# Earlier scheduling of the layer-0 modulation blocks (adaln columns 4 to 9) through the ab mixer, on the Vector, Scalar and Tensor queues, with matching PSUM bank order

A Trainium2 kernel in raw Bass, reviewed for correctness before it was run.

## The reference

~~~python
import jax, jax.numpy as jnp
from jax import lax
import numpy as np
D_MODEL = 1024
BATCH = 1
SEQ = 256
DEPTH = 2
GRID_W = 64
CTX_LEN = 256
EPS = 1e-6
ROPE_THETA = 10000.0
Q_BLOCK = 128
N_MOD = 6
CHUNK = 128
A_GROUPS = 4
A_WIDTH = 512
A_HEAD = A_WIDTH // A_GROUPS
B_WIDTH = 512
POOL_WINDOWS = (2, 4, 8, 16)
B_GROUP = B_WIDTH // len(POOL_WINDOWS)
AB_IN = 2 * A_WIDTH + B_WIDTH
AB_OUT = A_WIDTH + B_WIDTH
HEAD_DIM = 64
C_HEADS = 8
C_KV_HEADS = 2
C_Q = C_HEADS * HEAD_DIM
C_KV = C_KV_HEADS * HEAD_DIM
D_HEADS = 8
D_NOPE = 64
D_ROPE = 32
D_V = 64
Q_RANK = 384
KV_RANK = 256
OFF_KC = C_Q
OFF_VC = OFF_KC + C_KV
OFF_CQ = OFF_VC + C_KV
OFF_CKV = OFF_CQ + Q_RANK
OFF_KR = OFF_CKV + KV_RANK
CD_IN = OFF_KR + D_ROPE
CD_OUT = C_HEADS * HEAD_DIM + D_HEADS * D_V
D_FF = 2816
N_EXPERTS = 8
TOP_K = 2
D_FF_EXPERT = 2816
kernel_name = "hybrid_diffusion_prefix_trunk"
def rmsnorm(x, gain=None):
    xf = x.astype(jnp.float32)
    y = xf * lax.rsqrt(jnp.mean(xf * xf, axis=-1, keepdims=True) + EPS)
    if gain is not None:
        y = y * gain.astype(jnp.float32)
    return y.astype(x.dtype)
def modulate(x, shift, scale):
    return rmsnorm(x) * (1 + scale) + shift
def adaln(cvec, w, b):
    m = jax.nn.silu(cvec) @ w + b
    return tuple(jnp.split(m[:, None, :], N_MOD, axis=-1))
def axial_rope(length, rot_dim):
    rows = length // GRID_W
    row = jnp.repeat(jnp.arange(rows), GRID_W).astype(jnp.float32)
    col = jnp.tile(jnp.arange(GRID_W), rows).astype(jnp.float32)
    axis_dim = rot_dim // 2
    inv = ROPE_THETA ** (-jnp.arange(0, axis_dim, 2, dtype=jnp.float32) / axis_dim)
    ang = jnp.concatenate([row[:, None] * inv, col[:, None] * inv], axis=-1)
    return jnp.cos(ang), jnp.sin(ang)
def apply_rope(x, cos, sin):
    half = x.shape[-1] // 2
    shape = (1, x.shape[1]) + (1,) * (x.ndim - 3) + (half,)
    c = cos.reshape(shape).astype(x.dtype)
    s = sin.reshape(shape).astype(x.dtype)
    x1, x2 = x[..., :half], x[..., half:]
    return jnp.concatenate([x1 * c - x2 * s, x1 * s + x2 * c], axis=-1)
def block_attention(q, k, v, scale):
    b, lq, hkv, g, dk = q.shape
    nb = lq // Q_BLOCK
    qb = q.reshape(b, nb, Q_BLOCK, hkv, g, dk).transpose(1, 0, 2, 3, 4, 5)
    def one_block(qblk):
        s = jnp.einsum('bqhgd,bkhd->bhgqk', qblk, k, preferred_element_type=jnp.float32) * scale
        p = jax.nn.softmax(s, axis=-1).astype(v.dtype)
        return jnp.einsum('bhgqk,bkhd->bqhgd', p, v)
    o = lax.map(one_block, qb)
    return o.transpose(1, 0, 2, 3, 4, 5).reshape(b, lq, -1)
def chunk_gmlp(a, v_gain, w_s, b_s):
    u, v = a[..., :A_WIDTH], a[..., A_WIDTH:]
    v = rmsnorm(v, v_gain)
    b, l, _ = v.shape
    vc = v.reshape(b, l // CHUNK, CHUNK, A_GROUPS, A_HEAD)
    s = jnp.einsum('gpq,bcqgd->bcpgd', w_s, vc) + b_s.T[:, :, None]
    return u * s.reshape(b, l, A_WIDTH)
def multiscale_pool(z, w_pool, scale):
    b, l, _ = z.shape
    zf = z.astype(jnp.float32)
    cs = jnp.concatenate([jnp.zeros((b, 1, B_WIDTH), jnp.float32), jnp.cumsum(zf, axis=1)], axis=1)
    pos = jnp.arange(l)
    outs = []
    for g, w in enumerate(POOL_WINDOWS):
        lo = jnp.clip(pos - w // 2, 0, l)
        hi = jnp.clip(pos - w // 2 + w, 0, l)
        sl = slice(g * B_GROUP, (g + 1) * B_GROUP)
        csg = cs[..., sl]
        mean = (jnp.take(csg, hi, axis=1) - jnp.take(csg, lo, axis=1)) / (hi - lo).astype(jnp.float32)[None, :, None]
        outs.append((mean - zf[..., sl]).astype(z.dtype))
    pooled = jnp.stack(outs, axis=2)
    y = jnp.einsum('blgi,gio->blgo', pooled, w_pool).reshape(b, l, B_WIDTH)
    return y * scale
def ab_mixer(h, w_in, v_gain, w_s, b_s, w_pool, p_scale, w_out):
    z = h @ w_in
    ya = chunk_gmlp(jax.nn.gelu(z[..., :2 * A_WIDTH], approximate=False), v_gain, w_s, b_s)
    yb = multiscale_pool(z[..., 2 * A_WIDTH:], w_pool, p_scale)
    return jnp.concatenate([ya, yb], axis=-1) @ w_out
def cd_queries(z, q_gain, cq_gain, w_uq, rope_c, rope_d):
    b, l, _ = z.shape
    qc = rmsnorm(z[..., :OFF_KC].reshape(b, l, C_HEADS, HEAD_DIM), q_gain)
    qd = (rmsnorm(z[..., OFF_CQ:OFF_CKV], cq_gain) @ w_uq).reshape(b, l, D_HEADS, D_NOPE + D_ROPE)
    q_nope, q_rope = qd[..., :D_NOPE], qd[..., D_NOPE:]
    if rope_c is not None:
        qc = apply_rope(qc, *rope_c)
        q_rope = apply_rope(q_rope, *rope_d)
    qc = qc.reshape(b, l, C_KV_HEADS, C_HEADS // C_KV_HEADS, HEAD_DIM)
    qd = jnp.concatenate([q_nope, q_rope], axis=-1)[:, :, :, None, :]
    return qc, qd
def cd_keys(z, k_gain, ckv_gain, w_ukv, rope_c, rope_d):
    b, l, _ = z.shape
    kc = rmsnorm(z[..., OFF_KC:OFF_VC].reshape(b, l, C_KV_HEADS, HEAD_DIM), k_gain)
    vc = z[..., OFF_VC:OFF_CQ].reshape(b, l, C_KV_HEADS, HEAD_DIM)
    kv = (rmsnorm(z[..., OFF_CKV:OFF_KR], ckv_gain) @ w_ukv).reshape(b, l, D_HEADS, D_NOPE + D_V)
    kr = z[..., OFF_KR:][:, :, None, :]
    if rope_c is not None:
        kc = apply_rope(kc, *rope_c)
        kr = apply_rope(kr, *rope_d)
    kd = jnp.concatenate([kv[..., :D_NOPE], jnp.broadcast_to(kr, (b, l, D_HEADS, D_ROPE))], axis=-1)
    vd = kv[..., D_NOPE:]
    return kc, vc, kd, vd
def cd_attend(qc, qd, kc, vc, kd, vd, w_out):
    oc = block_attention(qc, kc, vc, HEAD_DIM ** -0.5)
    od = block_attention(qd, kd, vd, (D_NOPE + D_ROPE) ** -0.5)
    return jnp.concatenate([oc, od], axis=-1) @ w_out
def swiglu(h, w_gate, w_up, w_down):
    return (jax.nn.silu(h @ w_gate) * (h @ w_up)) @ w_down
def moe_swiglu(h, router, w_gate, w_up, w_down):
    b, l, d = h.shape
    hf = h.reshape(-1, d)
    logits = (hf @ router).astype(jnp.float32)
    top_v, top_i = lax.top_k(logits, TOP_K)
    top_w = jax.nn.softmax(top_v, axis=-1)
    gates = jnp.sum(jax.nn.one_hot(top_i, N_EXPERTS, dtype=jnp.float32) * top_w[..., None], axis=1).astype(h.dtype)
    y = jnp.zeros_like(hf)
    for e in range(N_EXPERTS):
        y = y + gates[:, e:e + 1] * swiglu(hf, w_gate[e], w_up[e], w_down[e])
    return y.reshape(b, l, d)
def setup_inputs(seed: int = 0) -> dict:
    key = jax.random.key(seed)
    ks = iter(jax.random.split(key, 32))
    n_even = (DEPTH + 1) // 2
    n_odd = DEPTH // 2
    D = D_MODEL
    def nrm(shape, scale):
        return scale * jax.random.normal(next(ks), shape, jnp.float32)
    def gain(shape):
        return 1.0 + 0.1 * jax.random.normal(next(ks), shape, jnp.float32)
    return {
        "x": nrm((BATCH, SEQ, D), 1.0),
        "c": nrm((BATCH, D), 1.0),
        "ctx": nrm((BATCH, CTX_LEN, D), 1.0),
        "c_ctx": nrm((D,), 1.0),
        "ada_w": nrm((DEPTH, D, N_MOD * D), D ** -0.5),
        "ada_b": nrm((DEPTH, N_MOD * D), 0.02),
        "ab_w_in": nrm((n_even, D, AB_IN), D ** -0.5),
        "a_v_gain": gain((n_even, A_WIDTH)),
        "a_w_s": nrm((n_even, A_GROUPS, CHUNK, CHUNK), CHUNK ** -0.5),
        "a_b_s": gain((n_even, A_GROUPS, CHUNK)),
        "b_w_pool": nrm((n_even, len(POOL_WINDOWS), B_GROUP, B_GROUP), B_GROUP ** -0.5),
        "b_scale": gain((n_even, B_WIDTH)),
        "ab_w_out": nrm((n_even, AB_OUT, D), AB_OUT ** -0.5),
        "ffn_w_gate": nrm((n_even, D, D_FF), D ** -0.5),
        "ffn_w_up": nrm((n_even, D, D_FF), D ** -0.5),
        "ffn_w_down": nrm((n_even, D_FF, D), D_FF ** -0.5),
        "cd_w_in": nrm((n_odd, D, CD_IN), D ** -0.5),
        "c_q_gain": gain((n_odd, HEAD_DIM)),
        "c_k_gain": gain((n_odd, HEAD_DIM)),
        "d_cq_gain": gain((n_odd, Q_RANK)),
        "d_ckv_gain": gain((n_odd, KV_RANK)),
        "d_w_uq": nrm((n_odd, Q_RANK, D_HEADS * (D_NOPE + D_ROPE)), Q_RANK ** -0.5),
        "d_w_ukv": nrm((n_odd, KV_RANK, D_HEADS * (D_NOPE + D_V)), KV_RANK ** -0.5),
        "cd_w_out": nrm((n_odd, CD_OUT, D), CD_OUT ** -0.5),
        "moe_router": nrm((n_odd, D, N_EXPERTS), D ** -0.5),
        "moe_w_gate": nrm((n_odd, N_EXPERTS, D, D_FF_EXPERT), D ** -0.5),
        "moe_w_up": nrm((n_odd, N_EXPERTS, D, D_FF_EXPERT), D ** -0.5),
        "moe_w_down": nrm((n_odd, N_EXPERTS, D_FF_EXPERT, D), D_FF_EXPERT ** -0.5),
        "final_gain": gain((D,)),
    }
def reference(x, c, ctx, c_ctx, ada_w, ada_b, ab_w_in, a_v_gain, a_w_s, a_b_s, b_w_pool, b_scale, ab_w_out,
              ffn_w_gate, ffn_w_up, ffn_w_down, cd_w_in, c_q_gain, c_k_gain, d_cq_gain, d_ckv_gain, d_w_uq,
              d_w_ukv, cd_w_out, moe_router, moe_w_gate, moe_w_up, moe_w_down, final_gain):
    seq = x.shape[1]
    rope_c = axial_rope(seq, HEAD_DIM)
    rope_d = axial_rope(seq, D_ROPE)
    t = ctx
    ctx_len = ctx.shape[1]
    def cat(a, b):
        return jnp.concatenate([a, b], axis=1)
    for layer in range(DEPTH):
        last = layer == DEPTH - 1
        odd = layer % 2 == 1
        i = layer // 2
        sh1, sc1, g1, sh2, sc2, g2 = adaln(c, ada_w[layer], ada_b[layer])
        if odd or not last:
            tsh1, tsc1, tg1, tsh2, tsc2, tg2 = adaln(c_ctx[None, :], ada_w[layer], ada_b[layer])
            ht = modulate(t, tsh1, tsc1)
        hx = modulate(x, sh1, sc1)
        if not odd:
            ab = (ab_w_in[i], a_v_gain[i], a_w_s[i], a_b_s[i], b_w_pool[i], b_scale[i], ab_w_out[i])
            mx = ab_mixer(hx, *ab)
            if not last:
                mt = ab_mixer(ht, *ab)
        else:
            zx = hx @ cd_w_in[i]
            zt = ht @ cd_w_in[i]
            qcx, qdx = cd_queries(zx, c_q_gain[i], d_cq_gain[i], d_w_uq[i], rope_c, rope_d)
            kcx, vcx, kdx, vdx = cd_keys(zx, c_k_gain[i], d_ckv_gain[i], d_w_ukv[i], rope_c, rope_d)
            kct, vct, kdt, vdt = cd_keys(zt, c_k_gain[i], d_ckv_gain[i], d_w_ukv[i], None, None)
            mx = cd_attend(qcx, qdx, cat(kct, kcx), cat(vct, vcx), cat(kdt, kdx), cat(vdt, vdx), cd_w_out[i])
            if not last:
                qct, qdt = cd_queries(zt, c_q_gain[i], d_cq_gain[i], d_w_uq[i], None, None)
                mt = cd_attend(qct, qdt, kct, vct, kdt, vdt, cd_w_out[i])
        x = x + g1 * mx
        if not last:
            t = t + tg1 * mt
        hx2 = modulate(x, sh2, sc2)
        h2 = hx2 if last else cat(modulate(t, tsh2, tsc2), hx2)
        if odd:
            f = moe_swiglu(h2, moe_router[i], moe_w_gate[i], moe_w_up[i], moe_w_down[i])
        else:
            f = swiglu(h2, ffn_w_gate[i], ffn_w_up[i], ffn_w_down[i])
        if last:
            x = x + g2 * f
        else:
            t = t + tg2 * f[:, :ctx_len]
            x = x + g2 * f[:, ctx_len:]
    return rmsnorm(x, final_gain)
_drawn_inputs = setup_inputs
def setup_inputs(seed=0):
    import zlib
    import numpy as np
    out = dict(_drawn_inputs(seed))
    spreads = {}
    factors = {'c_q_gain': 8.0, 'c_k_gain': 7.016, 'd_cq_gain': 3.794}
    for name, (base, spread) in spreads.items():
        noise = np.random.default_rng([zlib.crc32(name.encode()), seed]).standard_normal(out[name].shape)
        drawn = base * np.exp(spread * noise) if base else spread * noise
        out[name] = __import__('jax').numpy.asarray(drawn.astype(out[name].dtype))
    for name, factor in factors.items():
        out[name] = (out[name] * factor).astype(out[name].dtype)
    return out
~~~

## The kernel before

This version passed the check below.

Parts that the change does not touch are left out, as marked.

~~~python
from contextlib import ExitStack
import numpy as np
import concourse.bass as bass
from concourse import mybir
F32 = mybir.dt.float32
F32R = mybir.dt.float32r
I32 = mybir.dt.int32
U32 = mybir.dt.uint32
ALU = mybir.AluOpType
ACT = mybir.ActivationFunctionType
AX = mybir.AxisListType.X
P = 128
D = 1024
KD = D // P
SEQ = 256
NT = 4
EPS = 1e-6
GRID_W = 64
ROPE_THETA = 10000.0
AW = 512
POOL_WINDOWS = (2, 4, 8, 16)
FF = 2816
NE = 8
SLOTS = 128
FEW = SLOTS // 2
CAPS = (SEQ, SLOTS, SLOTS, SLOTS, FEW, FEW, FEW, FEW)
LIGHT = range(1, NE)
OVER = 3
CHUNKS = FF // 256
HEAVY_POINTS = [(w, s) for w in range(4, NE) for s in (5, 9, 13, 17, 20, 23, 27, 31)]
HEAVY_BEFORE = {(1, 0): [("hg", 0), ("hu", 0)], (1, 3): [("hd", 0)]}
HEAVY_BEFORE.update({at: [(kind, n)] for at, (n, kind) in zip(HEAVY_POINTS, [(n, k) for n in range(1, CHUNKS) for k in ("hg", "hu", "hd")])})
GATE_BLOCKS = (4, 5, 10, 11)
KIND = {0: 0, 1: 1, 3: 2, 4: 3}
CD_TILES = [range(4) if j in (2, 4, 5) else range(2, 4) for j in range(6)]
ZT0 = {2: 0, 4: 256, 5: 512}
CQ0, CKV0, KR0, CDIN = 768, 1152, 1408, 1440
RAW, SPL = 6, 3
SLAB = 2048
FFI = FF // 256
FIRST_SLABS = [("ada0", (cb, h)) for cb in range(4) for h in range(2)]
MIX_STEPS = [[(4, 0)], [(4, 1), (5, 0)], [(5, 1)], [(6, 0), (6, 1)], [(7, 0)], [(7, 1)]]
MIX_SLABS = []
for j_ in range(6):
    MIX_SLABS += [("ab_in", j_)] + [("ada0", key) for key in MIX_STEPS[j_]]
for h_ in range(2):
    MIX_SLABS += [("ab_out", (h_, q)) for q in range(2)] + [("ada0", (8 + h_, q)) for q in range(2)]
FFN_BLOCKS = [[]] + [[(0, 10)], [(0, 11)], [(1, 0)], [(1, 1)], [(1, 2)], [(1, 3)], [(1, 6), (1, 7)], [(1, 8), (1, 9)],
                     [(1, 4), (1, 5)], [(1, 10), (1, 11)]]
DIRECT = [(0, cb) for cb in range(4, 10)] + [block for step in FFN_BLOCKS for block in step]
def is_direct(stage, key):
    return stage == "ada1" or stage == "ada0" and key[0] >= 4
def ffn_order():
    order = [("ffn0", "g"), ("ffn0", "u"), ("ffn1", "g")]
# ... lines 55 to 63 left out
    for w in LIGHT:
        for s in range(33):
            order += HEAVY_BEFORE.get((w, s), []) + [(w, s)]
    return order
def slab_order():
    return ([(stage, 1, [key]) for stage, key in FIRST_SLABS + MIX_SLABS + ffn_order()] +
            [("cd_in", 1, list(range(6))), ("uq", 1, [0, 1]), ("ukv", 1, [0]),
             ("cd_out", 1, [(h, q) for h in range(2) for q in range(2)])] +
            [("moe", 1, moe_slabs()), ("over", OVER, [(0, s) for s in range(33)])])
def bank_order():
    out = []
    out.append(("start", 1, [("cT", 0)]))
    for cb in range(4):
        out.append(("ada0", 1, [(("m", cb), 5 + cb % 2, (cb, 1)), (("col", cb), 7)]))
    out.append(("ada0", 1, [(("bc", cb, who), 5 + who) for cb in (4, 5) for who in range(2)]))
    out.append(("norm0", 1, [(k, k % 5) for k in range(8)]))
    out.append(("wsT", 1, [("wsT", 4)]))
    out.append(("ab_in", 1, [((j, t), (4 * j + t) % 5) + ((j,) if t == 3 else ()) for j in range(6) for t in range(NT)]))
    out.append(("ab_s", 1, [(t, t) for t in range(NT)]))
    out.append(("ab_pool", 1, [(g, 4 + g) for g in range(4)]))
    out.append(("ab_ya", 1, [(g, g) for g in range(4)]))
    out.append(("ab_yb", 1, [(g, 4 + g) for g in range(4)]))
    for h in range(2):
        out.append(("ab_out", 1, [((h, t), (4 * h + t) % 5) + (((h, 1),) if t == 3 else ()) for t in range(NT)]))
        out.append(("ada0", 1, [(("col", cb), 7 - cb % 2) for cb in (6 + 2 * h, 7 + 2 * h)]))
    out.append(("norm1", 1, [(k, k % 5) for k in range(8)]))
    for i in range(FFI):
        out.append((f"ffn{i}", 1, [(("g", 0), 0), (("g", 1), 1, "g"), (("u", 0), 2), (("u", 1), 3, "u")]))
    for i in range(FFI):
        out.append((f"down{i}", 1, [(o, 4 + o % 4) + (("d",) if o == 7 else ()) for o in range(8)]))
        step = i + 1 if i < FFI - 2 else FFI - 1
        for n, (layer, cb) in enumerate(FFN_BLOCKS[step] if i != FFI - 2 else []):
            if cb in GATE_BLOCKS:
                out.append((f"ada{layer}", 1, [(("bc", cb, who), 4 + n + who) for who in range(2 - layer)]))
            else:
                out.append((f"ada{layer}", 1, [(("col", cb), 4 + n)]))
    out.append(("norm2", 1, [(k, k) for k in range(8)]))
    uses = [(j, t) for j in range(6) for t in range(NT) if t >= 2 or j in (2, 4, 5)]
    out.append(("cd_in", 1, [(u, n % 8) + ((u[0],) if u[1] == 3 else ()) for n, u in enumerate(uses)]))
    out.append(("cq", 1, [(b, b) for b in range(3)]))
    out.append(("ckv", 1, [(b, 4 + b) for b in range(2)]))
    out.append(("uq", 1, [((h, a), 2 * h + a) + ((h,) if a else ()) for h in range(2) for a in range(2)]))
    out.append(("ukv", 1, [((t, h), (4 + 2 * t + h) % 8) + ((0,) if (t, h) == (3, 1) else ()) for t in range(NT) for h in range(2)]))
# ... lines 107 to 174 left out
def shape_tables():
# ... lines 176 to 184 left out
    t["k_slot"] = np.tile(np.stack([np.arange(SLOTS), np.arange(SLOTS) % FEW]).astype(f) + f(1), (P, 1, 1))
    t["k_expert"] = np.tile(np.stack([np.arange(NE), np.array(CAPS), NE - np.arange(NE)]).astype(f), (P, 1, 1))
    t["k_pair"] = np.tile(np.eye(FEW, dtype=f), (2, 1))
# ... lines 188 to 196 left out
    cols = np.tile(np.arange(GRID_W), SEQ // GRID_W).astype(f)
# ... lines 198 to 213 left out
def build(nc, a, out):
    slabs, splits_made, directs_made, landed, held = {}, 0, 0, [0] * RAW, []
    for stage, times, keys in slab_order():
# ... lines 217 to 220 left out
        for i, key in enumerate(keys):
            direct = is_direct(stage, key)
            number = directs_made + len(made) if direct else splits_made + i
            made += [("direct" if direct else "split", number)]
            seat = len(held) + i - depth
            freed = None if seat < 0 else ("split", number - depth) if times > 1 else (held + made)[seat]
            slabs[stage, key] = (number, len(keys), slots[i], landed[slots[i]] + slots[:i].count(slots[i]), slots.count(slots[i]),
                                 freed)
        assert len({kind for kind, _ in made}) == 1
        if made[0][0] == "direct":
            directs_made += len(keys)
        else:
# ... lines 233 to 248 left out
    with ExitStack() as ctx:
        def sem(name):
            return ctx.enter_context(nc.semaphore(name))
        def sb(name, shape, dt=F32, into=None):
            return (into or ctx).enter_context(nc.sbuf_tensor(name, shape, dt))
# ... lines 254 to 256 left out
        X = sb("X", [P, NT, D])
# ... lines 258 to 270 left out
        bs_col, bscale_col, cq_gain, ckv_gain = pcols[:, 0:4], pcols[:, 4:8], pcols[:, 8:11], pcols[:, 11:13]
        ssq = sb("ssq", [P, NT, 12])
        rstd = sb("rstd", [P, NT, 12])
        root = sb("root", [P, NT, 12])
        rowmax = sb("rowmax", [P, 2, 32])
        rowsum = sb("rowsum", [P, 2, 32])
# ... lines 277 to 279 left out
        ps = [ctx.enter_context(nc.psum_tensor(f"bank{i}", [P, 512], F32)) for i in range(8)]
# ... lines 281 to 284 left out
        free0 = ExitStack()
        u = sb("u", [P, NT, AW], into=free0)
        v = sb("v", [P, NT, AW], into=free0)
        zp = sb("zp", [P, NT, AW], into=free0)
        vgain = sb("vgain", [P, AW], into=free0)
        band = sb("band", [P, 4, 2, 144], into=free0)
        wsT = sb("wsT", [P, 4, P], into=free0)
        wpool = sb("wpool", [P, 4, P], into=free0)
        vsq = zp[:, 2, :]
        htmpA = zp[:, 0:2, :]
        ws = zp[:, 3, :].rearrange("p (g q) -> p g q", g=4)
# ... lines 296 to 338 left out
        PT = sb("PT", [P, 2, 2, P], F32R, zone4)
# ... lines 340 to 470 left out
        NORM_TILES = [range(4), range(4), range(4), range(2, 4)]
# ... lines 472 to 483 left out
        COMPRESSED = [("cq", b_, 256, b_) for b_ in range(3)] + [("ckv", b_, 512, 4 + b_) for b_ in range(2)]
        def slab_size(stage, key):
            return {"uq": 3 * 384, "cd_in": 8 * min(256, CDIN - 256 * key) if stage == "cd_in" else 0}.get(stage, SLAB)
        def mod_rows(cb):
            return (zp if cb in (2, 3) else mrow)[0:5, cb % 2, :]
        LAST_SLABS = [("cd_out", (h, q)) for h in range(2) for q in range(2)]
        def unit(i):
# ... lines 491 to 509 left out
        ES = expert_slabs(0)
        MOE = moe_slabs()
# ... lines 512 to 520 left out
        def _(sp):
# ... lines 522 to 542 left out
            for stage, key in FIRST_SLABS + MIX_SLABS:
                if stage == "ab_in":
                    load(sp, stage, key, columns(a["ab_w_in"][0], slice(0, 8), 256 * key, 256 * key + 256))
                elif stage == "ab_out":
                    h, q = key
                    load(sp, stage, key, columns(a["ab_w_out"][0], slice(4 * q, 4 * q + 4), 512 * h, 512 * h + 512))
# ... lines 549 to 599 left out
        def _(act):
# ... lines 601 to 610 left out
            nc.scalar.activation(C4[:, :, 0:2], cs[:].rearrange("p (w k) -> p k w", w=2), ACT.Copy).then_inc(c_hi, 1)
            def gate(layer, cb):
                st = f"ada{layer}"
                for who in range(2 - layer):
# ... lines 615 to 617 left out
            def roots(i, ready=None):
                tiles = NORM_TILES[i]
                for t in tiles:
                    if ready:
                        act.wait_ge(ready, len(tiles) + t - tiles[0] + 1)
                    nc.scalar.activation(xn_all(i, t), xt(i, t), ACT.Square, accum_out=ssq[:, t, 0:1]).then_inc(sumsq[i], 1)
                act.wait_ge(meansq[i], 1)
                nc.scalar.activation(root[:, tiles[0]:4, 0:1], rstd[:, tiles[0]:4, 0:1], ACT.Sqrt).then_inc(rooted[i], 1)
            def norm(i, layer, kinds):
                ht = norm_scratch(i)[1]
                for cb in range(3 * kinds, 3 * kinds + 4):
                    await_emptied(act, f"ada{layer}", ("col", cb))
                for k in range(8):
                    b = full(act, f"norm{i}", k)
# ... lines 632 to 640 left out
                    emptied(ins, f"norm{i}", k)
            splits("ada0", *[(cb, h) for cb in range(2) for h in range(2)])
            splits("ada0", (2, 0), (2, 1))
            act.wait_ge(x_in, 32)
            roots(0)
            splits("ada0", (3, 0), (3, 1))
            for dst, src in ((ws, a["a_w_s"][0].rearrange("g p q -> p g q")),
                             (wpool[:], a["b_w_pool"][0].rearrange("g i o -> i g o")),
                             (band[:], a["k_band"]), (vgain[:], a["a_v_gain"][0].partition_broadcast(P))):
                act.dma_start(dst, src).then_inc(ab_consts, 16)
            for dst, src in ((ropec[:], a["k_ropec"]), (roped[:], a["k_roped"]),
                             (q_gain[:], a["c_q_gain"][0].partition_broadcast(P)),
                             (k_gain[:], a["c_k_gain"][0].partition_broadcast(P))):
                act.dma_start(dst, src).then_inc(l1_in, 16)
            await_emptied(act, "start", "cT")
            splits("ab_in", 0)
            norm(0, 0, 0)
            splits("ab_in", 1)
            for j in range(6):
                if j < 4:
                    splits("ab_in", j + 2)
                else:
                    splits("ab_out", (0, j - 4))
                if j in (3, 4):
                    gate(0, 1 + j)
                if j < 4:
                    for t in range(NT):
                        dst = (u if j < 2 else v)[:, t, (j % 2) * 256:(j % 2 + 1) * 256]
                        emptied(nc.scalar.activation(dst, full(act, "ab_in", (j, t))[:, 0:256], ACT.Gelu), "ab_in", (j, t))
                if j == 3:
                    for t in range(NT):
                        await_emptied(act, "ab_in", (3, t))
                        if t:
                            act.wait_ge(sumsq[4], t)
                        else:
                            await_emptied(act, "wsT", "wsT")
                        nc.scalar.activation(vsq, v[:, t, :], ACT.Square, accum_out=ssq[:, t, 1:2]).then_inc(sumsq[4], 1)
                    act.wait_ge(meansq[4], 1)
                    nc.scalar.activation(root[:, :, 1:2], rstd[:, :, 1:2], ACT.Sqrt).then_inc(rooted[4], 1)
            act.wait_ge(ab_consts, 16 * 4)
            for g in range(4):
                nc.scalar.activation(Hhi[:, g, :], full(act, "ab_ya", g)[:], ACT.Copy).then_inc(ya_hi, 1)
            for g in range(4):
# ... lines 684 to 686 left out
                emptied(nc.scalar.activation(ybtmp[:, g % 2, :], b[:], ACT.Copy, scale=bscale_col[:, g:g + 1]), "ab_yb", g)
            splits("ab_out", (1, 0), (1, 1))
            roots(1, x_ready[0])
            splits("ffn0", "g", "u")
# ... lines 691 to 698 left out
            def gates_of(step):
                for layer, cb in FFN_BLOCKS[step]:
                    if cb in GATE_BLOCKS:
                        gate(layer, cb)
            act.wait_ge(h_ready[1], 8)
            silu(0)
# ... lines 705 to 726 left out
            for a_ in range(2):
                if a_:
                    chain.wait()
                chain.mark(nc.scalar.activation(pT[:, 0, 0:384], Zx[:, a_, CQ0:CKV0], ACT.Square, accum_out=ssq[:, 2 + a_, 10:11]))
            for t in range(NT):
                src = Zx[:, t - 2, CKV0:KR0] if t >= 2 else Zt[:, t, 384:640]
                if t:
                    act.wait_ge(sumsq[5], t)
                nc.scalar.activation(pT[:, 1, 0:256], src, ACT.Square, accum_out=ssq[:, t, 11:12]).then_inc(sumsq[5], 1)
            act.wait_ge(meansq[5], 1)
            nc.scalar.activation(root[:], rstd[:], ACT.Sqrt).then_inc(rooted[5], 1)
            act.wait_ge(l1_in, 16 * 4)
            for n_, (stage, b_, cols, col) in enumerate(COMPRESSED):
                src = full(act, stage, b_)
                if n_ >= 2:
# ... lines 742 to 896 left out
            for t in range(2):
                act.wait_ge(y_done, t + 1)
                nc.scalar.activation(yM[:, t, :], X[:, 2 + t, :], ACT.Square, accum_out=ssq[:, t, 0:1]).then_inc(sumsq[6], 1)
            act.wait_ge(meansq[6], 1)
            nc.scalar.activation(root[:, 0:2, 0:1], rstd[:, 0:2, 0:1], ACT.Sqrt).then_inc(rooted[6], 1)
        @block.vector
        def _(dve):
            chain = Count(dve, dve_chain)
            V = nc.vector
# ... lines 906 to 908 left out
            def hi_lo(dst_hi, dst_lo, src, ready):
                chain.mark(V.tensor_copy(dst_hi, src))
                chain.wait()
                V.tensor_tensor(dst_lo, src, dst_hi.bitcast(F32), ALU.subtract).then_inc(ready, 1)
            def inverse_root(i, parts):
                for p_, (dst, src, n_) in enumerate(parts):
                    ins = V.tensor_scalar(dst, src, 1.0 / n_, EPS, ALU.mult, ALU.add)
# ... lines 916 to 919 left out
            def normalise(i):
                tiles = NORM_TILES[i]
                dve.wait_ge(sumsq[i], len(tiles))
                cols = (slice(None), slice(tiles[0], 4), slice(0, 1))
                inverse_root(i, [(rstd[cols], ssq[cols], D)])
                chain.mark(V.reciprocal(rstd[cols], root[cols]))
                chain.wait()
                for t in tiles:
                    V.tensor_scalar(xn_all(i, t), xt(i, t), rstd[:, t, 0:1], None, ALU.mult).then_inc(xn_ready[i], 1)
            def norm(i):
                for k in range(8):
                    await_emptied(dve, f"norm{i}", k)
                    hi_lo(H_of(i)[0][:, k, :], H_of(i)[1][:, k, :], norm_scratch(i)[1][:, k % 2, :], h_ready[i])
            def residual(stage, key, n_, t, gate, tmp, ready):
                h = key[0]
                cols = slice(512 * h, 512 * h + 512)
                b = full(dve, stage, key)
                if n_ >= 2:
                    dve.wait_ge(ready, n_ - 1)
                emptied(V.tensor_tensor(tmp, b[:], gate[:, cols], ALU.mult), stage, key)
                await_emptied(dve, stage, key)
                V.tensor_tensor(X[:, t, cols], X[:, t, cols], tmp, ALU.add).then_inc(ready, 1)
# ... lines 942 to 946 left out
            def mod_row(cb):
                b = full(dve, "ada0", ("m", cb))
                emptied(V.tensor_copy(mod_rows(cb)[0:4], b[0:4, :]), "ada0", ("m", cb))
            def mod_col(layer, cb):
                kind, st = KIND[cb // 2], f"ada{layer}"
                whos = 2 if in_pair(layer, cb) else 1
                b = full(dve, st, ("col", cb))[:, 0:8].rearrange("p (j w) -> p j w", w=2)[:, :, 0:whos]
                emptied(V.tensor_scalar(modcol[layer][:, kind, (cb % 2) * 4:(cb % 2 + 1) * 4, 0:whos], b, float(kind % 2),
                                        None, ALU.add), st, ("col", cb))
            def direct(layer, cb, h):
                number, _, slot, use, _, _ = slabs[f"ada{layer}", (cb, h)]
                n_ = DIRECT.index((layer, cb))
                place_ = n_ % 2
                pair = in_pair(layer, cb)
                if h == 0 and n_ >= 2:
# ... lines 962 to 965 left out
                    else:
                        full(dve, f"ada{before_}", ("col", at_))
                dve.wait_ge(raw_in[slot], 16 * (use + 1))
                if h == 0:
# ... lines 970 to 992 left out
            for cb in range(4):
                if cb == 3:
                    normalise(0)
                splits("ada0", (cb, 0), (cb, 1))
                if cb >= 1:
                    mod_row(cb - 1)
                if cb >= 2:
                    mod_col(0, cb - 2)
            mod_row(3)
            mod_col(0, 2)
            mod_col(0, 3)
            splits("ab_in", 0)
            norm(0)
            dve.wait_ge(c_hi, 1)
            await_emptied(dve, "start", "cT")
            dve.wait_ge(ab_consts, 16 * 4)
            emptied(V.tensor_copy(wsT[:], full(dve, "wsT", "wsT")[:]), "wsT", "wsT")
            await_emptied(dve, "wsT", "wsT")
            splits("ab_in", 1)
            for j in range(6):
                if j >= 4:
                    for t in range(NT):
                        b = full(dve, "ab_in", (j, t))
                        emptied(V.tensor_copy(zp[:, t, (j - 4) * 256:(j - 3) * 256], b[:, 0:256]), "ab_in", (j, t))
                if j < 4:
                    splits("ab_in", j + 2)
                if j < 5:
                    for cb, h in MIX_STEPS[j]:
                        direct(0, cb, h)
                if j == 3:
                    dve.wait_ge(sumsq[4], NT)
                    inverse_root(4, [(rstd[:, :, 1:2], ssq[:, :, 1:2], AW)])
                    chain.mark(V.reciprocal(rstd[:, :, 1:2], root[:, :, 1:2]))
                    chain.wait()
                    for t in range(NT):
                        V.scalar_tensor_tensor(out=v[:, t, :], in0=v[:, t, :], scalar=rstd[:, t, 1:2], in1=vgain[:],
                                               op0=ALU.mult, op1=ALU.mult).then_inc(v_ready, 1)
                if j == 4:
                    splits("ab_out", (0, 0))
            for t in range(NT):
                b = full(dve, "ab_s", t)
                for g in range(4):
                    cols = slice(g * P, (g + 1) * P)
                    ins = V.scalar_tensor_tensor(out=u[:, t, cols], in0=b[:, cols], scalar=bs_col[:, g:g + 1], in1=u[:, t, cols],
                                                 op0=ALU.add, op1=ALU.mult)
                    if g < 3:
                        chain.mark(ins)
                emptied(ins, "ab_s", t)
            def pooled(g):
                b = full(dve, "ab_pool", g)
                if g >= 2:
                    full(dve, "ab_yb", g - 2)
                emptied(V.tensor_copy(pooledT[:, g % 2, :], b[:]), "ab_pool", g)
            def yb(g):
                await_emptied(dve, "ab_yb", g)
                hi_lo(Hhi[:, 4 + g, :], Hlo[:, 4 + g, :], ybtmp[:, g % 2, :], y_ready)
            pooled(0)
            pooled(1)
            for g in range(4):
                b = full(dve, "ab_ya", g)
                dve.wait_ge(ya_hi, g + 1)
                emptied(V.tensor_tensor(Hlo[:, g, :], b[:], Hhi[:, g, :].bitcast(F32), ALU.subtract), "ab_ya", g)
            pooled(2)
            pooled(3)
            splits("ab_out", (0, 1))
            for g in range(4):
                yb(g)
            direct(0, 7, 1)
            splits("ab_out", (1, 0))
            direct(0, 8, 0)
            splits("ab_out", (1, 1))
            direct(0, 8, 1)
            def residuals(h, tiles):
                for t in tiles:
                    residual("ab_out", (h, t), 4 * h + t, t, gates[int(t < 2)][:, 0, :], u[:, t % 2, :], x_ready[0])
            residuals(0, (0, 1))
            direct(0, 9, 0)
            residuals(0, (2, 3))
            mod_col(0, 6)
            mod_col(0, 7)
            direct(0, 9, 1)
            residuals(1, range(4))
            mod_col(0, 8)
            mod_col(0, 9)
            normalise(1)
            splits("ffn0", "g", "u")
            norm(1)
            splits("ffn1", "g")
            def hidden(i, parity):
                for b_ in range(2):
                    await_emptied(dve, f"ffn{i}", ("g", b_))
                    b = full(dve, f"ffn{i}", ("u", b_))
                    emptied(V.tensor_tensor(am[:, b_, :], b[:], sg[:, b_, :], ALU.mult), f"ffn{i}", ("u", b_))
                for b_ in range(2):
                    await_emptied(dve, f"ffn{i}", ("u", b_))
                    ins = V.tensor_copy(acth[:, parity, b_, :], am[:, b_, :])
                    chain.mark(ins)
                chain.wait()
                for b_ in range(2):
                    V.tensor_tensor(actl[:, parity, b_, :], am[:, b_, :], acth[:, parity, b_, :].bitcast(F32),
                                    ALU.subtract).then_inc(ff_ready, 1)
            def add_down(i, outs):
                for o in outs:
# ... lines 1096 to 1104 left out
            for i in range(1, FFI):
                splits(f"ffn{i}", "u")
                splits(f"down{i - 1}", "d")
                for layer, cb in FFN_BLOCKS[i - 1]:
                    if cb not in GATE_BLOCKS:
                        mod_col(layer, cb)
                for layer, cb in FFN_BLOCKS[i]:
                    for h in range(2):
                        direct(layer, cb, h)
                hidden(i, i % 2)
                add_down(i - 1, range(4))
# ... lines 1116 to 1129 left out
            norm(2)
            V.memset(ssq[:], 1.0).then_inc(ssq_clear, 1)
            dve.wait_ge(ssq_clear, 1)
            ahead = [("cd_in", 3), ("cd_in", 4), ("cd_in", 5), ("uq", 0), ("uq", 1), ("ukv", 0)]
# ... lines 1134 to 1136 left out
            for j in range(6):
# ... lines 1138 to 1140 left out
                if j == 2:
                    for t in range(NT):
# ... lines 1143 to 1146 left out
                        chain.wait()
                        chain.mark(V.tensor_reduce(ssq[:, t, h0:10], heads(sq[:, 0:n_], 10 - h0), AX, ALU.add))
            dve.wait_ge(l1_in, 16 * 4)
            dve.wait_ge(sumsq[5], NT)
            chain.wait()
            inverse_root(5, [(rstd[:, :, 0:10], ssq[:, :, 0:10], 64), (rstd[:, :, 10:11], ssq[:, :, 10:11], 384),
                             (rstd[:, :, 11:12], ssq[:, :, 11:12], 256)])
            chain.mark(V.reciprocal(rstd[:], root[:]))
            chain.wait()
            for a_ in range(2):
                V.tensor_scalar(Zx[:, a_, CQ0:CKV0], Zx[:, a_, CQ0:CKV0], rstd[:, 2 + a_, 10:11], None, ALU.mult).then_inc(cn_ready, 1)
            for t in range(NT):
                x = Zx[:, t - 2, CKV0:KR0] if t >= 2 else Zt[:, t, 384:640]
                V.tensor_scalar(x, x, rstd[:, t, 11:12], None, ALU.mult).then_inc(cn_ready, 1)
            for n_, (stage, b_, cols, col) in enumerate(COMPRESSED):
                await_emptied(dve, stage, b_)
                hi_lo(H1hi[:, col, 0:cols], H1lo[:, col, 0:cols], X[:, 0, (n_ % 2) * 512:(n_ % 2) * 512 + cols], cqn_ready)
            def rope(x, tmp, table, a_, n_, half):
                s = table[:, a_, 1, :].unsqueeze(1).to_broadcast([P, n_, 2 * half])
# ... lines 1166 to 1172 left out
            for t in range(NT):
                if t < 2:
                    k_ = heads(Zt[:, t, 0:128], 2)
                else:
                    x10 = heads(Zx[:, t - 2, 0:640], 10)
                    q_, k_ = x10[:, 0:8, :], x10[:, 8:10, :]
                    chain.mark(V.tensor_tensor(q_, q_, rstd[:, t, 0:8].unsqueeze(2).to_broadcast([P, 8, 64]), ALU.mult))
                    chain.wait()
                    chain.mark(V.tensor_tensor(q_, q_, q_gain[:].unsqueeze(1).to_broadcast([P, 8, 64]), ALU.mult))
                chain.mark(V.tensor_tensor(k_, k_, rstd[:, t, 8:10].unsqueeze(2).to_broadcast([P, 2, 64]), ALU.mult))
                chain.wait()
                ins = V.tensor_tensor(k_, k_, k_gain[:].unsqueeze(1).to_broadcast([P, 2, 64]), ALU.mult)
# ... lines 1185 to 1219 left out
            for i in range(34):
# ... lines 1221 to 1225 left out
                if 2 <= i:
                    br, h, a_ = unit(i - 2)
                    await_emptied(dve, "att", ("s", i - 2))
                    chain.mark(V.reciprocal(rowsum[:, 1, i - 2:i - 1], rowsum[:, 0, i - 2:i - 1]))
                    chain.wait()
                    b = full(dve, "att", ("o", i - 2))
# ... lines 1232 to 1362 left out
            def out_lo(st, w, it=0):
                for h in range(2):
# ... lines 1365 to 1369 left out
                    emptied(V.tensor_tensor(yel[:, h, :], b[:], yeh[:, h, :].bitcast(F32), ALU.subtract), st, ("d", w, h))
            def add_out(st, w, gate, outs, it=0):
                for o in outs:
                    t, h = o // 2, o % 2
                    b = full(dve, st, ("y", w, o), it)
                    y = yM[:, t, 512 * h:512 * h + 512]
                    emptied(V.scalar_tensor_tensor(out=y, in0=b[:], scalar=gate(t), in1=y, op0=ALU.mult, op1=ALU.add), st, ("y", w, o))
            def few_product(w, c):
                n_ = 256 if c < 5 else 128
# ... lines 1379 to 1476 left out
            for t in range(2):
                V.tensor_tensor(X[:, 2 + t, :], X[:, 2 + t, :], yM[:, t, :], ALU.add).then_inc(y_done, 1)
            dve.wait_ge(sumsq[6], 2)
            inverse_root(6, [(rstd[:, 0:2, 0:1], ssq[:, 0:2, 0:1], D)])
            chain.mark(V.reciprocal(rstd[:, 0:2, 0:1], root[:, 0:2, 0:1]))
            chain.wait()
            for t in range(2):
                V.scalar_tensor_tensor(out=yM[:, t, :], in0=X[:, 2 + t, :], scalar=rstd[:, t, 0:1], in1=fgain[:],
                                       op0=ALU.mult, op1=ALU.mult).then_inc(fin_ready, 1)
        @block.tensor
        def _(pe):
            T = nc.tensor
            def used(ins):
                ins.then_inc(slab_used, 1)
            def columns_of(cb):
                await_emptied(pe, "ada0", ("m", cb))
                pe.wait_ge(first_bias_in, 16 * 4)
                row, b = mod_rows(cb), bank(pe, "ada0", ("col", cb))
                for j in range(4):
                    ins = T.matmul(b[:, 2 * j:2 * j + 2], row[:, j * P:(j + 1) * P], sel[:, :, 0], start=True, stop=True)
                filled(ins, "ada0", ("col", cb))
            def rows_of(cb, h):
                b = bank(pe, "ada0", ("m", cb)) if h == 0 else ps[banks["ada0", ("m", cb)][0]]
                wh, wl = slab(pe, "ada0", (cb, h), (4, 512))
                for k in range(4):
                    T.matmul(b[0:4, :], C4[:, 4 * h + k, :], wh[:, k, :], start=(h == 0 and k == 0), stop=False)
                    ins = T.matmul(b[0:4, :], C4[:, 4 * h + k, :], wl[:, k, :], start=False, stop=(h == 1 and k == 3))
                used(ins)
            def spread(layer, cb):
                st, sums = f"ada{layer}", acc[:, DIRECT.index((layer, cb)) % 2, :, :]
                rows_done(pe, layer, cb)
                if cb in GATE_BLOCKS:
# ... lines 1509 to 1511 left out
                    return
                b = bank(pe, st, ("col", cb))
                for j in range(4):
                    for who in range(2 if in_pair(layer, cb) else 1):
                        ins = T.matmul(b[:, 2 * j + who:2 * j + who + 1], sums[:, who, j * P:(j + 1) * P], ones[:, 0:1],
                                       start=True, stop=True)
                filled(ins, st, ("col", cb))
            def norm(i):
                tiles = NORM_TILES[i]
# ... lines 1521 to 1548 left out
            filled(T.transpose(bank(pe, "start", "cT")[:, 0:29], crows[:], ident[0:29, 0:29]), "start", "cT")
            pe.wait_ge(c_lo, 1)
            pe.wait_ge(sel_in, 16)
            for cb in range(4):
                for h in range(2):
                    rows_of(cb, h)
                if cb >= 1:
                    columns_of(cb - 1)
            columns_of(3)
            norm(0)
            pe.wait_ge(ones_in, 16)
            pe.wait_ge(ab_consts, 16 * 4)
            b = bank(pe, "wsT", "wsT")
            for g in range(4):
                ins = T.transpose(b[:, g * P:(g + 1) * P], ws[:, g, :], ident[:])
            filled(ins, "wsT", "wsT")
            for j in range(6):
                project("ab_in", [(j, 256)], 8, range(4), tok(Hhi, Hlo), lambda t: (j, t), None if j else h_ready[0])
                if j in (2, 3):
                    spread(0, 2 + j)
            for t in range(NT):
                pe.wait_ge(v_ready, t + 1)
                b = bank(pe, "ab_s", t)
                for g in range(4):
                    ins = T.matmul(b[:, g * P:(g + 1) * P], wsT[:, g, :], v[:, t, g * P:(g + 1) * P], start=True, stop=True)
                filled(ins, "ab_s", t)
            def pool(g):
                await_emptied(pe, "ab_in", (4 + g // 2, 3))
                b = bank(pe, "ab_pool", g)
                for s_ in range(2):
                    for a_ in range(2):
                        c0 = 256 * s_ + 112 * a_
                        ins = T.matmul(b[:, c0:c0 + 144], zp[:, 2 * s_ + a_, g * P:(g + 1) * P], band[:, g, a_, :],
                                       start=(s_ == 0 and a_ == 0), stop=(s_ == 1 and a_ == 1), skip_group_check=True)
                filled(ins, "ab_pool", g)
            def yb(g):
                await_emptied(pe, "ab_pool", g)
                filled(T.matmul(bank(pe, "ab_yb", g)[:], wpool[:, g, :], pooledT[:, g % 2, :], start=True, stop=True), "ab_yb", g)
            for g in range(4):
                pool(g)
            for g in range(4):
                b = bank(pe, "ab_ya", g)
                for t in range(NT):
                    await_emptied(pe, "ab_s", t)
                    ins = T.transpose(b[:, t * P:(t + 1) * P], u[:, t, g * P:(g + 1) * P], ident[:])
                filled(ins, "ab_ya", g)
            for g in range(4):
                yb(g)
            for g in range(4):
                await_emptied(pe, "ab_ya", g)
            for h in range(2):
                project("ab_out", [((h, 0), 512), ((h, 1), 512)], 4, range(4), tok(Hhi, Hlo), lambda t: (h, t),
                        late=None if h else (y_ready, 4))
                spread(0, 6 + 2 * h)
                spread(0, 7 + 2 * h)
            norm(1)
            def hidden(kind, i):
                wh, wl = slab(pe, f"ffn{i}", kind, (8, 256))
                for b_ in range(2):
                    b = bank(pe, f"ffn{i}", (kind, b_))
                    for k in range(KD):
                        if kind == "g" and i == 0 and b_ == 0:
                            pe.wait_ge(h_ready[1], k + 1)
                        cols = slice(b_ * P, (b_ + 1) * P)
                        ins = product(pe, b[:], wh[:, k, cols], wl[:, k, cols], Hhi[:, k, :], Hlo[:, k, :], k == 0, k == KD - 1)
                    if b_ == 0:
                        filled(ins, f"ffn{i}", (kind, b_))
                    if b_ == 0 and kind == "g" and i >= 2:
                        for layer, cb in FFN_BLOCKS[i - 1]:
                            spread(layer, cb)
                used(ins)
            def down(i):
                pe.wait_ge(ff_ready, i * 2 + 2)
# ... lines 1622 to 1641 left out
            for layer, cb in FFN_BLOCKS[FFI - 1]:
                spread(layer, cb)
            norm(2)
            for j in range(6):
# ... lines 1646 to 1973 left out
_INS = ["x", "c", "ctx", "c_ctx", "ada_w", "ada_b", "ab_w_in", "a_v_gain", "a_w_s", "a_b_s", "b_w_pool", "b_scale",
        "ab_w_out", "ffn_w_gate", "ffn_w_up", "ffn_w_down", "cd_w_in", "c_q_gain", "c_k_gain", "d_cq_gain",
        "d_ckv_gain", "d_w_uq", "d_w_ukv", "cd_w_out", "moe_router", "moe_w_gate", "moe_w_up", "moe_w_down", "final_gain"]
def kernel(**inputs):
# ... lines 1978 to 1983 left out
    for name, value in given.items():
        arrays[f"in_{name}_dram"] = value
        args[name] = nc.dram_tensor(f"in_{name}_dram", value.shape, mybir.dt.from_np(value.dtype), kind="ExternalInput").ap()
    out = nc.dram_tensor("out_0_dram", (1, SEQ, D), F32, kind="ExternalOutput").ap()
# ... lines 1988 to 1991 left out
~~~

## The change

The change pulls the direct adaln blocks of layer 0 forward, so that their Vector work and the small spreading matmuls fill gaps in the ab_in projections instead of lengthening the ab_out phase. Gates 4 and 5 are evacuated one step earlier on the Scalar engine. Column blocks 6 and 7 are spread after ab_in 3 and 4 into banks 7 and 6, and blocks 8 and 9 after the first half of ab_out. The Vector loop over `j` is unrolled by hand so that weight splits, direct blocks, the v normalisation and the pooled-input copies can be interleaved freely.

~~~diff
--- before.py
+++ after.py
@@ -78,15 +78,17 @@
     out.append(("ada0", 1, [(("bc", cb, who), 5 + who) for cb in (4, 5) for who in range(2)]))
     out.append(("norm0", 1, [(k, k % 5) for k in range(8)]))
     out.append(("wsT", 1, [("wsT", 4)]))
     out.append(("ab_in", 1, [((j, t), (4 * j + t) % 5) + ((j,) if t == 3 else ()) for j in range(6) for t in range(NT)]))
+    out.append(("ada0", 1, [(("col", 6), 7), (("col", 7), 6)]))
     out.append(("ab_s", 1, [(t, t) for t in range(NT)]))
     out.append(("ab_pool", 1, [(g, 4 + g) for g in range(4)]))
     out.append(("ab_ya", 1, [(g, g) for g in range(4)]))
     out.append(("ab_yb", 1, [(g, 4 + g) for g in range(4)]))
     for h in range(2):
         out.append(("ab_out", 1, [((h, t), (4 * h + t) % 5) + (((h, 1),) if t == 3 else ()) for t in range(NT)]))
-        out.append(("ada0", 1, [(("col", cb), 7 - cb % 2) for cb in (6 + 2 * h, 7 + 2 * h)]))
+        if h == 0:
+            out.append(("ada0", 1, [(("col", 8), 7), (("col", 9), 6)]))
     out.append(("norm1", 1, [(k, k % 5) for k in range(8)]))
     for i in range(FFI):
         out.append((f"ffn{i}", 1, [(("g", 0), 0), (("g", 1), 1, "g"), (("u", 0), 2), (("u", 1), 3, "u")]))
     for i in range(FFI):
@@ -656,14 +658,14 @@
             splits("ab_in", 0)
             norm(0, 0, 0)
             splits("ab_in", 1)
             for j in range(6):
+                if j in (2, 3):
+                    gate(0, 2 + j)
                 if j < 4:
                     splits("ab_in", j + 2)
                 else:
                     splits("ab_out", (0, j - 4))
-                if j in (3, 4):
-                    gate(0, 1 + j)
                 if j < 4:
                     for t in range(NT):
                         dst = (u if j < 2 else v)[:, t, (j % 2) * 256:(j % 2 + 1) * 256]
                         emptied(nc.scalar.activation(dst, full(act, "ab_in", (j, t))[:, 0:256], ACT.Gelu), "ab_in", (j, t))
@@ -1007,29 +1009,40 @@
             await_emptied(dve, "start", "cT")
             dve.wait_ge(ab_consts, 16 * 4)
             emptied(V.tensor_copy(wsT[:], full(dve, "wsT", "wsT")[:]), "wsT", "wsT")
             await_emptied(dve, "wsT", "wsT")
+            def pooled_input(j):
+                for t in range(NT):
+                    b = full(dve, "ab_in", (j, t))
+                    emptied(V.tensor_copy(zp[:, t, (j - 4) * 256:(j - 3) * 256], b[:, 0:256]), "ab_in", (j, t))
             splits("ab_in", 1)
-            for j in range(6):
-                if j >= 4:
-                    for t in range(NT):
-                        b = full(dve, "ab_in", (j, t))
-                        emptied(V.tensor_copy(zp[:, t, (j - 4) * 256:(j - 3) * 256], b[:, 0:256]), "ab_in", (j, t))
-                if j < 4:
-                    splits("ab_in", j + 2)
-                if j < 5:
-                    for cb, h in MIX_STEPS[j]:
-                        direct(0, cb, h)
-                if j == 3:
-                    dve.wait_ge(sumsq[4], NT)
-                    inverse_root(4, [(rstd[:, :, 1:2], ssq[:, :, 1:2], AW)])
-                    chain.mark(V.reciprocal(rstd[:, :, 1:2], root[:, :, 1:2]))
-                    chain.wait()
-                    for t in range(NT):
-                        V.scalar_tensor_tensor(out=v[:, t, :], in0=v[:, t, :], scalar=rstd[:, t, 1:2], in1=vgain[:],
-                                               op0=ALU.mult, op1=ALU.mult).then_inc(v_ready, 1)
-                if j == 4:
-                    splits("ab_out", (0, 0))
+            direct(0, 4, 0)
+            splits("ab_in", 2)
+            direct(0, 4, 1)
+            splits("ab_in", 3)
+            direct(0, 5, 0)
+            direct(0, 5, 1)
+            splits("ab_in", 4)
+            direct(0, 6, 0)
+            direct(0, 6, 1)
+            splits("ab_in", 5)
+            direct(0, 7, 0)
+            direct(0, 7, 1)
+            splits("ab_out", (0, 0))
+            dve.wait_ge(sumsq[4], NT)
+            inverse_root(4, [(rstd[:, :, 1:2], ssq[:, :, 1:2], AW)])
+            chain.mark(V.reciprocal(rstd[:, :, 1:2], root[:, :, 1:2]))
+            chain.wait()
+            for t in range(NT):
+                V.scalar_tensor_tensor(out=v[:, t, :], in0=v[:, t, :], scalar=rstd[:, t, 1:2], in1=vgain[:],
+                                       op0=ALU.mult, op1=ALU.mult).then_inc(v_ready, 1)
+            mod_col(0, 6)
+            direct(0, 8, 0)
+            pooled_input(4)
+            mod_col(0, 7)
+            splits("ab_out", (0, 1))
+            direct(0, 8, 1)
+            pooled_input(5)
             for t in range(NT):
                 b = full(dve, "ab_s", t)
                 for g in range(4):
                     cols = slice(g * P, (g + 1) * P)
@@ -1053,28 +1066,21 @@
                 dve.wait_ge(ya_hi, g + 1)
                 emptied(V.tensor_tensor(Hlo[:, g, :], b[:], Hhi[:, g, :].bitcast(F32), ALU.subtract), "ab_ya", g)
             pooled(2)
             pooled(3)
-            splits("ab_out", (0, 1))
             for g in range(4):
                 yb(g)
-            direct(0, 7, 1)
             splits("ab_out", (1, 0))
-            direct(0, 8, 0)
-            splits("ab_out", (1, 1))
-            direct(0, 8, 1)
+            direct(0, 9, 0)
+            direct(0, 9, 1)
             def residuals(h, tiles):
                 for t in tiles:
                     residual("ab_out", (h, t), 4 * h + t, t, gates[int(t < 2)][:, 0, :], u[:, t % 2, :], x_ready[0])
-            residuals(0, (0, 1))
-            direct(0, 9, 0)
-            residuals(0, (2, 3))
-            mod_col(0, 6)
-            mod_col(0, 7)
-            direct(0, 9, 1)
-            residuals(1, range(4))
+            splits("ab_out", (1, 1))
+            residuals(0, range(4))
             mod_col(0, 8)
             mod_col(0, 9)
+            residuals(1, range(4))
             normalise(1)
             splits("ffn0", "g", "u")
             norm(1)
             splits("ffn1", "g")
@@ -1563,10 +1569,10 @@
                 ins = T.transpose(b[:, g * P:(g + 1) * P], ws[:, g, :], ident[:])
             filled(ins, "wsT", "wsT")
             for j in range(6):
                 project("ab_in", [(j, 256)], 8, range(4), tok(Hhi, Hlo), lambda t: (j, t), None if j else h_ready[0])
-                if j in (2, 3):
-                    spread(0, 2 + j)
+                if 1 <= j < 5:
+                    spread(0, 3 + j)
             for t in range(NT):
                 pe.wait_ge(v_ready, t + 1)
                 b = bank(pe, "ab_s", t)
                 for g in range(4):
@@ -1598,10 +1604,11 @@
                 await_emptied(pe, "ab_ya", g)
             for h in range(2):
                 project("ab_out", [((h, 0), 512), ((h, 1), 512)], 4, range(4), tok(Hhi, Hlo), lambda t: (h, t),
                         late=None if h else (y_ready, 4))
-                spread(0, 6 + 2 * h)
-                spread(0, 7 + 2 * h)
+                if h == 0:
+                    spread(0, 8)
+                    spread(0, 9)
             norm(1)
             def hidden(kind, i):
                 wh, wl = slab(pe, f"ffn{i}", kind, (8, 256))
                 for b_ in range(2):
~~~

## The check

The check is the build for the chip, then a run in the instruction-level simulator with its race detector on. The run must end, and the outputs must be finite and agree with the reference within bounds. The ways it can end:

A. it passes
B. a data race: two accesses to the same memory (SBUF, PSUM or DRAM) that nothing orders, a PSUM bank conflict among them
C. a semaphore race: a wait that different increments can meet, or an increment or clear that is not ordered with a wait and can change what the wait sees
D. deadlock or hang: instructions wait on each other for ever, whether the build finds the cycle, the simulator stops, or the run times out
E. NaN or inf turns up in an output or on the way
F. wrong values: finite, but they differ from the reference by more than the check allows
G. a read of memory that was never written or still holds another tile's data, or an access out of bounds
H. the build refuses the kernel: no space, an operand or instruction that the hardware rules do not allow, or a check of the builder such as low-precision accumulation
I. the chip stops the program with an error

## The review, before the run

**Cross-engine order of Vector and Scalar (least trust).** Both queues call `splits` on every split slab of ada0, ab_in and ab_out. The hidden helper almost certainly follows the visible `ya_hi` pattern. There the Scalar engine writes the high part with an `ACT.Copy`. The Vector engine waits, then subtracts it to get the low part. An ACTIVATE has no second tensor operand, so the subtraction cannot be on the Scalar engine. A Vector `splits(X)` therefore waits for the Scalar `splits(X)`.

Scalar order around `j == 3`:
- `splits("ab_in", 5)`, four Gelus, four Squares that raise `sumsq[4]` to 4;
- `act.wait_ge(meansq[4], 1)`, then the Sqrt that raises `rooted[4]`;
- only at `j == 4`, `splits("ab_out", (0, 0))`.

New Vector order:
- `direct(0, 7, 1)`;
- `splits("ab_out", (0, 0))`;
- `dve.wait_ge(sumsq[4], NT)`, then `inverse_root(4, ...)`, the producer of `meansq[4]`.

The Scalar engine holds at `meansq[4]`, still 0, before it makes the high part of ab_out (0,0). The Vector engine holds for that high part before it can raise `meansq[4]`. That is a two-engine cycle.

The old code ran `inverse_root(4...)` in the `j == 3` trip and `splits("ab_out", (0, 0))` at the end of `j == 4`, matching Scalar order. Two other places keep the same discipline. `normalise(0)` precedes the Vector splits of ada0 (3,·), as `roots(0)` precedes the Scalar ones. `normalise(1)` precedes ffn0, as `roots(1)` does.

The Tensor engine then starves. Project 5 needs banks 1, 2 and 3, still held by (4,0), (4,1) and (4,2). `pooled_input(4)`, which empties them, lies behind the stuck split.

The one escape would be a Vector split that does not read the Scalar result. Nothing visible suggests it.

**Raw slots (6).** The load order is unchanged. Number MIX_SLABS from ab_in 0 = 0. The Vector engine consumes 0, 2, 1, 5, 3, 7, 4, 6, 10, 8, 9, 12, 11, 13, 14, 16, 15, 17, 18, 20, 21, 19. Each slab n needs everything up to n−6 consumed. For example, 10 needs up to 4, 12 needs up to 6 and 14 needs up to 8. All hold, and direct and split numbers each stay in order.

**Split slots (3).** ab_in 4 needs project 1, ab_in 5 needs project 2, and ab_out (0,0) needs project 3. All are reachable.

**Banks 5 to 7.**
- Bank 5: bc(4,0), bc(5,0), pool 1, yb 1.
- Bank 6: bc(4,1), bc(5,1), col 7, pool 2, yb 2, col 9.
- Bank 7: col 3, col 6, pool 3, yb 3, col 8.

The Tensor order, with `spread(0, 3 + j)` for j = 1 to 4, matches the new `bank_order`. `mod_col(0, 6)` and `mod_col(0, 7)` come before the pools that reuse those banks.

**Early gates.** `spread(0, 4)` follows project 1 and needs `direct(0, 4, 1)`. That needs only raw data and ab_in 2, which the Scalar engine makes at j = 0. Scalar `gate(0, 4)` at j = 2 is satisfiable, and so is gate 5.

**acc parity.** `direct(0, 6, 0)` waits for bc 4 and `direct(0, 7, 0)` for bc 5. `direct(0, 8, 0)` waits for col 6 and `direct(0, 9, 0)` for col 7. All of these spreads are issued without needing the waiting block.

**zp reuse.** `vsq` is `zp[:, 2, :]`. `pooled_input(4)` still follows the wait for `sumsq[4]` = 4, so it does not overwrite live scratch. `ws` and `htmpA` are finished before the loop.

**modcol.** The Scalar norm still awaits cols 6 to 9 emptied.

**Numerics, shapes and dtypes.** No operand, shape or accumulation flag changed, so nothing new arises there.

Chances: A 6%, B 2%, C 1%, D 88%, E 0.5%, F 1%, G 0.5%, H 1%, I 0%.

Forecast: D.

## The result

The version deadlocked.

~~~text
DeadlockException: Deadlock detected!
simulate(): machine quiescent with 49 timeline(s) still parked — deadlock:
  core 0 I-126: parked on SemWait { wait: SyncWait { sync_type: semaphore, id: 110, ant_name: Some("lo_ready2"), wait_mode: sem_ge_imm, wait_value: Some(5), wait_reg: None }, receive_overhead_ns: 0 }
  core 0 I-17691: parked on SemWait { wait: SyncWait { sync_type: semaphore, id: 96, ant_name: Some("barrier_Pool_Activation_PE_DVE_SP_gather"), wait_mode: sem_ge_imm, wait_value: Some(4), wait_reg: None }, receive_overhead_ns: 8 }
  core 0 I-1984: parked on SemWait { wait: SyncWait { sync_type: semaphore, id: 163, ant_name: Some("meansq4"), wait_mode: sem_ge_imm, wait_value: Some(1), wait_reg: None }, receive_overhead_ns: 8 }
  core 0 I-1986: parked on DeviceAcquire { device: Engine { engine: Activation, component: WAIT_STAGE }, role: OTHER, parts: DeviceParts { mask: 65535, mode: 0 } }
  core 0 I-4386: parked on SemWait { wait: SyncWait { sync_type: semaphore, id: 106, ant_name: Some("hi_ready"), wait_mode: sem_ge_imm, wait_value: Some(15), wait_reg: None }, receive_overhead_ns: 7 }
  core 0 I-4388: parked on DeviceAcquire { device: Engine { engine: DVE, component: WAIT_STAGE }, role: OTHER, parts: DeviceParts { mask: 65535, mode: 0 } }
  core 0 I-4390: parked on DeviceAcquire { device: Engine { engine: DVE, component: WAIT_STAGE }, role: OTHER, parts: DeviceParts { mask: 65535, mode: 0 } }
  core 0 I-4392: parked on DeviceAcquire { device: Engine { engine: DVE, component: WAIT_STAGE }, role: OTHER, parts: DeviceParts { mask: 65535, mode: 0 } }
  core 0 I-4393: parked on DeviceAcquire { device: Engine { engine: DVE, component: WAIT_STAGE }, role: OTHER, parts: DeviceParts { mask: 65535, mode: 0 } }
  core 0 I-4394: parked on DeviceAcquire { device: Engine { engine: DVE, component: WAIT_STAGE }, role: OTHER, parts: DeviceParts { mask: 65535, mode: 0 } }
  core 0 I-4395: parked on DeviceAcquire { device: Engine { engine: DVE, component: WAIT_STAGE }, role: OTHER, parts: DeviceParts { mask: 65535, mode: 0 } }
  core 0 I-4397: parked on DeviceAcquire { device: Engine { engine: DVE, component: WAIT_STAGE }, role: OTHER, parts: DeviceParts { mask: 65535, mode: 0 } }
  core 0 I-4400: parked on DeviceAcquire { device: Engine { engine: DVE, component: WAIT_STAGE }, role: OTHER, parts: DeviceParts { mask: 65535, mode: 0 } }
  core 0 I-8301: parked on DeviceAcquire { device: Engine { engine: PE, component: WAIT_STAGE }, role: OTHER, parts: DeviceParts { mask: 65535, mode: 0 } }
[cut]
~~~

## The repair

A later version passed the same check. Against the failing version:

~~~diff
--- before.py
+++ after.py
@@ -1021,28 +1021,28 @@
             splits("ab_in", 3)
             direct(0, 5, 0)
             direct(0, 5, 1)
             splits("ab_in", 4)
             direct(0, 6, 0)
             direct(0, 6, 1)
             splits("ab_in", 5)
             direct(0, 7, 0)
             direct(0, 7, 1)
-            splits("ab_out", (0, 0))
             dve.wait_ge(sumsq[4], NT)
             inverse_root(4, [(rstd[:, :, 1:2], ssq[:, :, 1:2], AW)])
             chain.mark(V.reciprocal(rstd[:, :, 1:2], root[:, :, 1:2]))
             chain.wait()
             for t in range(NT):
                 V.scalar_tensor_tensor(out=v[:, t, :], in0=v[:, t, :], scalar=rstd[:, t, 1:2], in1=vgain[:],
                                        op0=ALU.mult, op1=ALU.mult).then_inc(v_ready, 1)
             mod_col(0, 6)
             direct(0, 8, 0)
+            splits("ab_out", (0, 0))
             pooled_input(4)
             mod_col(0, 7)
             splits("ab_out", (0, 1))
             direct(0, 8, 1)
             pooled_input(5)
             for t in range(NT):
                 b = full(dve, "ab_s", t)
                 for g in range(4):
                     cols = slice(g * P, (g + 1) * P)
~~~

## Which parts matter

Each of these was run through the same check:

- only the part of the repair at lines 1030 to 1030 (from `splits("ab_out", (0, 0))`) of the failing version: deadlocked, as before
- only the part of the repair at lines 1040 to 1040 (from `pooled_input(4)`) of the failing version: deadlocked, as before

## Why

The fault is the new position of one Vector call, `splits("ab_out", (0, 0))`, placed just before `dve.wait_ge(sumsq[4], NT)` and `inverse_root(4, ...)`.

**Scalar queue, in code order**
1. In the trip `j == 3`: `splits("ab_in", 5)`, the Gelus, then four Squares that each raise `sumsq[4]`.
2. `act.wait_ge(meansq[4], 1)`, then the Sqrt that raises `rooted[4]`.
3. In the trip `j == 4`: `splits("ab_out", (0, j - 4))`, which makes the high part of ab_out (0, 0).

**Vector queue, in code order, failing version**
1. `direct(0, 7, 1)`.
2. `splits("ab_out", (0, 0))`, which needs that high part.
3. `dve.wait_ge(sumsq[4], NT)` and `inverse_root(4, ...)`, which the Scalar engine's `meansq[4]` wait depends on.

The Scalar engine stops at its step 2, and the raise it needs is in Vector step 3. The Vector engine stops at its step 2, and the part it needs is made in Scalar step 3. Each engine runs its queue in order, so neither gets further.

**The message**
- `meansq4`, wait value 1, is the Scalar side. Activation work is parked behind it.
- `hi_ready`, wait value 15, is the Vector side. The split slabs in order are eight of ada0 (blocks 0 to 3, two halves each), six of ab_in, then ab_out (0, 0). That last one is the 15th. The instructions numbered just after it are parked on the DVE wait stage.
- `lo_ready2`, wait value 5, fits the same slab. Counted from zero it is split 14. With `SPL` = 3 it sits in slot 2, after splits 2, 5, 8 and 11, so it is that slot's fifth use.

The engine waiting on `lo_ready2` is not named. A load on the SP queue fits. ab_out (0, 0) is number 14 in `MIX_SLABS` counted from zero, and with six raw slots number 20, ada0 (9, 0), waits for its place.

The Tensor engine is a victim. In project 5, tile 1 uses bank 1, which (4, 0) still holds. `pooled_input(4)` empties it, and that call lies behind the stuck Vector split. The semaphore on which the Tensor engine waits is not in the printed part of the message.

**The repair**
It deletes the call at line 1030 and puts it back after `direct(0, 8, 0)`, behind `inverse_root(4, ...)`. The Vector engine then raises `meansq[4]` first, the Scalar engine goes on to its `j == 4` split, and the Vector split is met. This cures the cycle; no wait is dropped or weakened.

The two parts are one move, and the runs show that neither works alone.
- Insertion alone leaves the call at line 1030, so the same cycle stands.
- Deletion alone leaves no Vector call for the low part of ab_out (0, 0), which project ab_out needs. Those runs are reported only as deadlocked, so the exact waits in them are inferred.

The rest of the change survives into the passing version unaltered: the new `bank_order` entries, the earlier gates, the moved spreads, and the other reordered Vector calls. None of it causes the deadlock.

**Not settled**
- Putting the call directly after `inverse_root(4, ...)` should break the cycle as well (not run). Nothing shows that it must also follow `mod_col(0, 6)` and `direct(0, 8, 0)`.
- The bodies of `splits` and most of `inverse_root` are left out above. That `splits` waits on `hi_ready` is read from the message and the count; that `inverse_root` raises `meansq[4]` is inferred from the Scalar engine's wait on it and from the repair.

## On a chip

Yes: this is a cycle of semaphore waits between two in-order engine queues, so a chip would hang until the execution timeout. That rests on the code order and on the Trainium skill page "Debugging Trainium Hangs", which gives unsatisfiable semaphore waits as a cause of kernel hangs; no chip run is shown.

## The review in hindsight

The forecast was right, and for the right reason. The deciding step was to write out both queues around `j == 3` and compare the positions of two hand-offs: "The Scalar engine holds at `meansq[4]`, still 0, before it makes the high part of ab_out (0,0)." The message shows exactly this pair, `meansq4` at 1 and `hi_ready` at 15.

The body of `splits` was not available. The review inferred from the visible `ya_hi` pattern that the Vector half waits for the Scalar half, said so, and named the one escape. The `hi_ready` wait confirms the inference. The old position of the call, at the end of the `j == 4` trip and after the normalisation, supported it too.

The knock-on effect on the Tensor engine agrees with the bank arithmetic. The places it cleared (banks 5 to 7, early gates, `acc` parity, `zp`) stand unchanged in the version that passed. The raw slots differ there in one place: ada0 (8, 0), number 16, is now consumed before ab_out (0, 0), number 14. Its load needs the numbers up to 10 consumed, and they are by then.

## What to carry to other kernels

When a loop on one engine is unrolled and its calls reordered, list every hand-off in both directions between that engine and each partner, in the code order of both queues. If engine A waits for B's item 1 before it produces item 2, and B waits for item 2 before it produces item 1, the kernel deadlocks, even though every count of increments matches its waits. A call that looks like local work, such as the low half of a hi/lo split whose high half another engine makes, still counts as a wait on that engine. When the message prints a wait value for a semaphore that one engine raises in queue order, and no producer call has been left out, count the increments in producer order up to that value: this names the item the waiter needs, and that item or an earlier one has not been made.
